# A change to a kernel

A Trainium2 kernel in Tile for eight cores. Each change is traced through the code before it is run; then its result is given, and at the end why.

## The inputs

From the reference program:

~~~python
D_MODEL = 1024
BATCH = 1
SEQ = 1024
DEPTH = 2
CHUNK = 64
EPS = 1e-6
NEG = -1e30
TINY = 1e-30
N_BRANCH = 3
BR_WIDTH = D_MODEL // 2
A_HEADS = 4
A_DK = BR_WIDTH // A_HEADS
A_DV = BR_WIDTH // A_HEADS
B_HEADS = 8
B_KV_HEADS = 2
B_HD = BR_WIDTH // B_HEADS
B_GROUP = B_HEADS // B_KV_HEADS
B_ROT = B_HD // 4
ROPE_THETA = 500000.0
WINDOW = 128
WIN_PREV_CHUNKS = WINDOW // CHUNK - 1
C_HEADS = 4
C_DK = BR_WIDTH // C_HEADS
C_DV = BR_WIDTH // C_HEADS
CONV_W = 4
SPLIT_SIZES = (
    A_HEADS * A_DK, A_HEADS * A_DK, A_HEADS * A_DV, BR_WIDTH,
    B_HEADS * B_HD, B_KV_HEADS * B_HD, B_KV_HEADS * B_HD, BR_WIDTH,
    2 * C_HEADS * C_DK, C_HEADS * C_DV, 2 * C_HEADS, C_HEADS * C_DV, BR_WIDTH,
)
N_IN = sum(SPLIT_SIZES)
kernel_name = "hybrid_hgrn2_swa_mlstm_gated"
_drawn_inputs = setup_float32
def setup_float32(seed: int = 0) -> dict:
    key = jax.random.key(0)
    ks = jax.random.split(key, 16)
    f32 = jnp.float32
    nrm = lambda k, shp, sc: jax.random.normal(k, shp, f32) * sc
    f_bias = jnp.broadcast_to(jnp.linspace(3.0, 6.0, C_HEADS, dtype=f32), (DEPTH, C_HEADS))
    mlstm_gate_b = jnp.concatenate([nrm(ks[8], (DEPTH, C_HEADS), 0.1),
                                    f_bias + nrm(ks[9], (DEPTH, C_HEADS), 0.1)], axis=-1)
    return {
        "x": nrm(ks[0], (BATCH, SEQ, D_MODEL), 1.0),
        "norm_g": 1.0 + nrm(ks[1], (DEPTH, D_MODEL), 0.02),
        "w_in": nrm(ks[2], (DEPTH, D_MODEL, N_IN), D_MODEL ** -0.5),
        "conv_w": nrm(ks[3], (DEPTH, CONV_W, 2 * C_HEADS * C_DK), CONV_W ** -0.5),
        "conv_b": nrm(ks[4], (DEPTH, 2 * C_HEADS * C_DK), 0.01),
        "hgrn_lb": nrm(ks[5], (DEPTH, A_HEADS * A_DK), 0.5),
        "hgrn_norm_g": 1.0 + nrm(ks[6], (DEPTH, A_DV), 0.02),
        "attn_sinks": nrm(ks[7], (DEPTH, B_HEADS), 0.5),
        "mlstm_gate_b": mlstm_gate_b,
        "mlstm_norm_g": 1.0 + nrm(ks[10], (DEPTH, C_HEADS * C_DV), 0.02),
        "w_mg": nrm(ks[11], (DEPTH, D_MODEL, N_BRANCH * D_MODEL), D_MODEL ** -0.5),
        "b_mg": nrm(ks[12], (DEPTH, N_BRANCH * D_MODEL), 0.01),
        "w_br": nrm(ks[13], (DEPTH, N_BRANCH, BR_WIDTH, D_MODEL), BR_WIDTH ** -0.5),
        "w_out": nrm(ks[14], (DEPTH, D_MODEL, D_MODEL), D_MODEL ** -0.5),
        "final_g": 1.0 + nrm(ks[15], (D_MODEL,), 0.02),
    }
def setup_float32(seed=0):
    import zlib
    import numpy as np
    out = dict(_drawn_inputs(seed))
    spreads = {}
    factors = {'norm_g': 3.284,
     'conv_b': 32.382,
     'hgrn_lb': 3.288,
     'hgrn_norm_g': 6.184,
     'attn_sinks': 64.0,
     'mlstm_norm_g': 8.0,
     'b_mg': 8.0,
     'final_g': 8.196}
    for name, (base, spread) in spreads.items():
        noise = np.random.default_rng([zlib.crc32(name.encode()), seed]).standard_normal(out[name].shape)
        drawn = base * np.exp(spread * noise) if base else spread * noise
        out[name] = __import__('jax').numpy.asarray(drawn.astype(out[name].dtype))
    for name, factor in factors.items():
        out[name] = (out[name] * factor).astype(out[name].dtype)
    return out
def setup_inputs():
    return {k: jnp.asarray(v).astype(jnp.bfloat16) for k, v in setup_float32(0).items()}
~~~

## The kernel

This version passes the check below. Parts that the changes do not touch are left out, as marked.

~~~python
import math
import numpy as np
import ml_dtypes
from concourse import mybir, bass
bf = mybir.dt.bfloat16
f32 = mybir.dt.float32
u8 = mybir.dt.uint8
AF = mybir.ActivationFunctionType
ALU = mybir.AluOpType
ALL = [list(range(8))]
EPS = 1e-6
DK = 128
LN_C = math.log(0.25 * DK ** -0.5)
DEPTH = 2
def input_shard_spec():
    return {"x": (None, ("core_a", "core_b", "hbm"), None)}
def _tables():
    n = np.arange(128)
    s, t = n[:, None], n[None, :]
    bfl = ml_dtypes.bfloat16
    ident = np.eye(128, dtype=np.float32)
    tri = (s <= t).astype(np.float32)
# ... lines 23 to 41 left out
    def lev(L):
        return ((s // (2 * L) == t // (2 * L)) & (s % (2 * L) < L) & (t % (2 * L) >= L)).astype(np.uint8)
# ... lines 44 to 48 left out
    m.append(np.eye(128, dtype=np.uint8))
# ... lines 50 to 52 left out
def kernel(tc, ins, outs):
    nc = tc.nc
    V, S, G, T = nc.vector, nc.scalar, nc.gpsimd, nc.tensor
# ... lines 56 to 59 left out
    cf_d = nc.inline_tensor(cf_np, name="tab_cf")
# ... lines 61 to 63 left out
    s4 = (pid // 4) * 4
    h128 = hd * 128
    p128 = pid * 128
    from contextlib import ExitStack
    with ExitStack() as st:
        con = st.enter_context(tc.sbuf_pool(name="con", bufs=1))
        wp = st.enter_context(tc.sbuf_pool(name="wp", bufs=1))
        act = st.enter_context(tc.sbuf_pool(name="act", bufs=1))
        wk = st.enter_context(tc.sbuf_pool(name="wk", bufs=2))
        ps = st.enter_context(tc.psum_pool(name="ps", bufs=1))
        def pp(name, shape=(128, 512), dt=f32):
            return ps.tile(list(shape), dt, name=name, tag="p", bufs=3)
        def pm(name, shape=(128, 512), dt=f32):
            return ps.tile(list(shape), dt, name=name, tag="m", bufs=5)
        def tb2(name, own=False):
            return wk.tile([128, 512], bf, name=name, bufs=1) if own else wk.tile([128, 512], bf, name=name, tag="b1", bufs=6)
        def tf4(name):
            return wk.tile([128, 512], f32, name=name, tag="f2", bufs=6)
        def blk(ap, b):
            return ap[:, b * 128:(b + 1) * 128]
        ld = nc.sync.dma_start
        st.enter_context(tc.manual_schedule(engines={mybir.EngineType.SP}))
        xb = con.tile([128, 1024], bf, name="xb")
        ld(out=xb[:], in_=ins["x"][0])
        prn = con.tile([16, 128], bf, name="prn")
        ld(out=prn[:], in_=ins["norm_g"][:, :].rearrange("l (k p) -> (l k) p", p=128))
        cft = con.tile([128, 384], f32, name="cft")
        selo = con.tile([8, 512], f32, name="selo")
        ld(out=cft[:, 0:128], in_=cf_d[:, 0:128])
        cbt = con.tile([128, 384], bf, name="cbt")
        ld(out=cbt[:], in_=cb_d[:, :])
        identf, trif, onesf = cft[:, 0:128], cft[:, 128:256], cft[:, 256:384]
        ident, neg, rot = cbt[:, 0:128], cbt[:, 128:256], cbt[:, 256:384]
        wf_, wa_, wc_, wb_, wg_ = [], [], [], [], []
        def win_alloc():
            wf_.append(wp.tile([128, 8, 640], bf, name="wf"))
            wa_.append(wp.tile([128, 8, 256], bf, name="wa"))
            wc_.append(wp.tile([128, 8, 384], bf, name="wc"))
            wb_.append(wp.tile([128, 8, 130], bf, name="wb"))
            wg_.append(wp.tile([128, 8, 384], bf, name="wg"))
        win_alloc()
        def lw(l, dst, off, n):
            ld(out=dst, in_=ins["w_in"][l].rearrange("(k p) n -> p k n", p=128)[:, :, bass.ds(off, n)])
        kv = (pid // 4) * 64
        def win_first(l):
            lw(l, wf_[l][:, :, 0:128], h128 + 512, 128)
            lw(l, wb_[l][:, :, 0:64], kv + 2688, 64)
            lw(l, wb_[l][:, :, 64:128], pid * 64 + 2816, 64)
            lw(l, wb_[l][:, :, 128:129], hd + 4864, 1)
            lw(l, wb_[l][:, :, 129:130], hd + 4868, 1)
        def win_rest(l):
            lw(l, wf_[l][:, :, 128:256], h128, 128)
            lw(l, wa_[l][:, :, 0:128], h128 + 1024, 128)
            lw(l, wa_[l][:, :, 128:256], h128 + 1536, 128)
            lw(l, wf_[l][:, :, 256:384], h128 + 3328 + 512, 128)
            lw(l, wf_[l][:, :, 384:512], h128 + 3328, 128)
            lw(l, wf_[l][:, :, 512:576], pid * 64 + 2048, 64)
            lw(l, wf_[l][:, :, 576:640], kv + 2560, 64)
            lw(l, wc_[l][:, :, 0:128], h128 + 4352, 128)
            lw(l, wc_[l][:, :, 128:256], h128 + 5384, 128)
            lw(l, wc_[l][:, :, 256:384], h128 + 4872, 128)
        def load_mg(l):
            g = ins["w_mg"][l].rearrange("(k p) n -> p k n", p=128)
            for b in range(3):
                ld(out=wg_[l][:, :, 128 * b:128 * b + 128], in_=g[:, :, bass.ds(p128 + 1024 * b, 128)])
        def load_br(l):
            out = []
            w = ins["w_br"][l].rearrange("b (k p) n -> b p k n", p=128)
            for b in (1, 0, 2):
                t = wp.tile([128, 4, 1024], bf, name=f"wbr{b}")
                ld(out=t[:], in_=w[b])
                out.append(t)
            return [out[1], out[0], out[2]]
        def load_out(l):
            out = []
            w = ins["w_out"][l].rearrange("(k p) n -> p k n", p=128)
            for j in range(2):
                t = wp.tile([128, 8, 512], bf, name=f"wo{j}")
                ld(out=t[:], in_=w[:, :, 512 * j:512 * j + 512])
                out.append(t)
            return out
        win_first(0)
        NR = 28
        prow = con.tile([NR, 128], bf, name="prow")
        sinkb = con.tile([128, 2], bf, name="sinkb")
        gbb = con.tile([128, 2, 2], bf, name="gbb")
        hm = con.tile([128, 1], f32, name="hm")
        cbrow = con.tile([1, 2, 2, 128], bf, name="cbrow")
        cs = con.tile([128, 2048], bf, name="cs")
        cosT, sinT = cs[:, 0:1024], cs[:, 1024:2048]
        mkt = con.tile([128, 448], u8, name="mkt")
        def load_params():
            la = S.dma_start
            la(out=prow[0:8, :], in_=ins["conv_w"][:, :, bass.ds(h128 + 512, 128)].rearrange("l t p -> (l t) p"))
            la(out=prow[8:16, :], in_=ins["conv_w"][:, :, bass.ds(h128, 128)].rearrange("l t p -> (l t) p"))
            la(out=prow[22:28, :], in_=ins["b_mg"][:, :].rearrange("l (b n) -> (l b) n", b=3)[:, bass.ds(p128, 128)])
            la(out=prow[16:18, :], in_=ins["hgrn_lb"][:, bass.ds(h128, 128)])
            la(out=prow[18:20, :], in_=ins["hgrn_norm_g"][:, :])
            la(out=prow[20:22, :], in_=ins["mlstm_norm_g"][:, bass.ds(h128, 128)])
            for l in range(2):
                la(out=gbb[:, l, 0:1], in_=ins["mlstm_gate_b"][l][bass.ds(hd, 1)].partition_broadcast(128))
                la(out=gbb[:, l, 1:2], in_=ins["mlstm_gate_b"][l][bass.ds(hd + 4, 1)].partition_broadcast(128))
                la(out=sinkb[:, l:l + 1], in_=ins["attn_sinks"][l][bass.ds(pid, 1)].partition_broadcast(128))
            la(out=hm[:], in_=hm_d[bass.ds(pid, 1), :].rearrange("a b -> (a b)").partition_broadcast(128))
            la(out=cbrow[:, 0], in_=ins["conv_b"][:, bass.ds(h128 + 512, 128)].unsqueeze(0))
            la(out=cbrow[:, 1], in_=ins["conv_b"][:, bass.ds(h128, 128)].unsqueeze(0))
            la(out=cft[:, 128:384], in_=cf_d[:, 128:384])
            la(out=selo[:], in_=cf_d[0:8, bass.ds(s4 * 128 + 384, 512)])
        onesb = con.tile([128, 512], bf, name="onesb")
        V.memset(onesb[:], 1.0)
        mhalf = con.tile([128, 4], f32, name="mhalf")
        V.memset(mhalf[:], -0.5)
        usend = act.tile([128, 8, 2, 128], bf, name="usend")
        G.memset(usend[:], 0.0)
        gn = con.tile([128, 16], f32, name="gn")
        def rms(x):
            junk = wk.tile([128, 1024], bf, name="junk", tag="b2", bufs=4)
            ss = wk.tile([128, 2], f32, name="ssx")
            for i in range(2):
                sq = S.activation(junk[:, 512 * i:512 * i + 512], x[:, 512 * i:512 * i + 512], AF.Square, scale=1.0 / 32,
                                  accum_out=ss[:, i:i + 1])
            V.tensor_scalar(out=ss[:, 0:1], in0=ss[:, 0:1], scalar1=ss[:, 1:2], scalar2=EPS, op0=ALU.add, op1=ALU.add)
            rs = wk.tile([128, 1], f32, name="rsx")
            G.tensor_tensor(out=rs[:], in0=ss[:, 0:1], in1=mhalf[:, 0:1], op=ALU.pow)
            return rs, sq
        def gather(l, xin):
            rs, sq = rms(xin[:])
            hh = [tf4("hh"), tf4("hh")]
            mine = [act.tile([128, 4, 128], bf, name=f"mine{i}") for i in range(2)]
            every = [act.tile([128, 8, 4, 128], bf, name=f"every{i}") for i in range(2)]
            V.tensor_scalar(out=hh[0][:], in0=xin[:, 0:512], scalar1=rs[:], scalar2=None, op0=ALU.mult)
            S.activation(hh[1][:], xin[:, 512:1024], AF.Copy, scale=rs[:])
            if l == 0:
                pn_ = pm("pgn", (128, 16), bf)
                T.transpose(pn_[:], prn[:], ident[0:16, 0:16])
                V.tensor_copy(gn[:], pn_[:])
            for i in range(2):
                ph = pm("ph", (128, 4, 128))
                for k in range(4):
                    T.transpose(ph[:, k, :], blk(hh[i], k), identf)
                V.tensor_tensor(out=mine[i][:], in0=ph[:],
                                in1=gn[:, 8 * l + 4 * i:8 * l + 4 * i + 4].unsqueeze(2).to_broadcast([128, 4, 128]), op=ALU.mult)
            with tc.collective(replica_groups=ALL, shared_outs=[every[0][:], every[1][:]], sems=2) as cc:
                for i in range(2):
                    inc = cc.remote_dma_broadcast_einops(every[i][:], mine[i][:], remote_sem=cc.sems[i],
                                                         repeat="R p k t -> S p R k t")
                for i in range(2):
                    cc.wait_inc(cc.sems[i], inc, acquire=[every[i][:]])
            return mine, every, sq
        def a2a(dst, src):
            with tc.collective(replica_groups=ALL, shared_outs=[dst[:]], sems=1) as cc:
                (r,) = cc.sems
                inc = cc.remote_dma_broadcast_einops(dst[:], src[:], remote_sem=r, rearrange="R p S c t -> S p R c t")
                cc.wait_inc(r, inc, acquire=[dst[:]])
        mine, every, sq = gather(0, xb)
        with tc.issue_after(sq.ins if hasattr(sq, "ins") else sq):
            load_params()
        V.tensor_copy(wf_[0][0:1, 0, 128:129], mine[1][0:1, 3, 0:1])
        win_rest(0)
        load_mg(0)
        ld(out=cs[:], in_=cs_d[:, :])
        ld(out=mkt[:], in_=mk_d[:, :])
        wbr = load_br(0)
        wo = load_out(0)
        pc = con.tile([128, NR], f32, name="pc")
        gh = con.tile([128, 2, 2], f32, name="gh")
        lb = con.tile([128, 2], f32, name="lb")
        dl = con.tile([128, 1], f32, name="dl")
        c1 = con.tile([128, 2], f32, name="c1")
        rr = con.tile([128, 2], f32, name="rr")
        c1s = con.tile([128, 2], f32, name="c1s")
        c1n = con.tile([128, 2], f32, name="c1n")
        bmh = con.tile([128, 6], f32, name="bmh")
        sink = con.tile([128, 2], f32, name="sink")
        gb = con.tile([128, 2, 2], f32, name="gb")
        def prep():
            p = pm("ppar", (128, NR), bf)
            T.transpose(p[:], prow[:], ident[0:NR, 0:NR])
            V.tensor_copy(pc[:], p[:])
            V.tensor_scalar(out=gh[:, 0, :], in0=pc[:, 18:20], scalar1=0.5, scalar2=None, op0=ALU.mult)
            V.tensor_scalar(out=gh[:, 1, :], in0=pc[:, 20:22], scalar1=0.25, scalar2=None, op0=ALU.mult)
            V.tensor_scalar(out=bmh[:], in0=pc[:, 22:28], scalar1=0.5, scalar2=None, op0=ALU.mult)
            V.memset(lb[:], 0.0)
            V.tensor_tensor(out=dl[:], in0=pc[:, 17:18], in1=pc[:, 16:17], op=ALU.subtract)
            S.activation(dl[:], dl[:], AF.Tanh, scale=0.5)
            V.tensor_scalar(out=lb[:, 1:2], in0=dl[:], scalar1=0.5, scalar2=0.5, op0=ALU.mult, op1=ALU.add)
            V.tensor_scalar(out=c1[:], in0=lb[:], scalar1=-0.5, scalar2=0.5, op0=ALU.mult, op1=ALU.add)
            V.tensor_scalar(out=c1[:], in0=c1[:], scalar1=1e-12, scalar2=None, op0=ALU.max)
            V.reciprocal(rr[:], c1[:])
            V.tensor_tensor(out=rr[:], in0=rr[:], in1=lb[:], op=ALU.mult)
            V.tensor_scalar(out=rr[:], in0=rr[:], scalar1=1.0, scalar2=None, op0=ALU.add)
            V.tensor_scalar(out=c1s[:], in0=c1[:], scalar1=0.5 * DK ** -0.5, scalar2=None, op0=ALU.mult)
            V.tensor_scalar(out=c1n[:], in0=c1s[:], scalar1=-1.0, scalar2=None, op0=ALU.mult)
            V.tensor_copy(sink[:], sinkb[:])
            V.tensor_copy(gb[:], gbb[:])
        t8 = lambda nm, n=8: wk.tile([128, n], f32, name=nm)
        def layer(l, mine, every, xin, wbr, wo):
            wf, wa, wc, wb, wg = wf_[l], wa_[l], wc_[l], wb_[l], wg_[l]
            def ev(sl, k):
                return every[k // 4][:, sl, k % 4, :]
            own = bass.ds(s4, 4)
            def fm(c0, name, sl=None):
                p = pp(name)
                for k in range(8):
                    T.matmul(p[:], lhsT=wf[:, k, c0:c0 + 128], rhs=ev(own if sl is None else sl, k),
                             start=(k == 0), stop=(k == 7))
                return p
            pf = fm(0, "pf")
            bv = wk.tile([128, 8, 64], bf, name="bv", bufs=1)
            zb = wk.tile([128, 8, 64], bf, name="zb", bufs=1)
            tzb = wk.tile([128, 8, 64], bf, name="tzb", tag="b1", bufs=6)
            ig, fgt = t8("ig"), t8("fgt")
            pvs = []
            for t0, n in ((0, 3), (3, 3), (6, 2)):
                pv = pm("pvs", (128, 3, 130))
                for i in range(n):
                    for k in range(8):
                        T.matmul(pv[:, i, :], lhsT=ev(t0 + i, k), rhs=wb[:, k, :], start=(k == 0), stop=(k == 7))
                pvs.append((t0, n, pv))
            if l == 0:
                prep()
            diag = wk.tile([128, 8, 128], bf, name="diag", bufs=1)
            V.tensor_tensor(out=diag[:].rearrange("p (j t) c -> p j t c", j=2),
                            in0=ident.unsqueeze(1).unsqueeze(1).to_broadcast([128, 2, 4, 128]),
                            in1=pc[:, 0:16].rearrange("p (j l t) -> p j l t", j=2, l=2)[:, :, l, :].unsqueeze(3).to_broadcast([128, 2, 4, 128]), op=ALU.mult)
            c1c, rc, c1sc, c1nc = c1[:, l:l + 1], rr[:, l:l + 1], c1s[:, l:l + 1], c1n[:, l:l + 1]
            sg = tf4("sg")
            S.activation(sg[:], pf[:], AF.Tanh, scale=0.5)
            y = tf4("y")
            V.tensor_scalar(out=y[:], in0=sg[:], scalar1=rc, scalar2=2.0 ** -60, op0=ALU.add, op1=ALU.max)
            mc = tf4("mc")
            G.tensor_scalar(out=mc[:], in0=y[:], scalar1=2.0 ** -50, scalar2=math.log(1e-30) - math.log(0.5 * 2.0 ** -60),
                            op0=ALU.is_lt, op1=ALU.mult)
            for t0, n, pv in pvs:
                sl = slice(t0, t0 + n)
                V.tensor_scalar(out=fgt[:, sl], in0=pv[:, 0:n, 129], scalar1=gb[:, l, 1:2], scalar2=None, op0=ALU.add)
                V.tensor_scalar(out=ig[:, sl], in0=pv[:, 0:n, 128], scalar1=gb[:, l, 0:1], scalar2=None, op0=ALU.add)
                S.activation(tzb[:, sl], pv[:, 0:n, 64:128], AF.Tanh, scale=0.5)
                S.copy(bv[:, sl], pv[:, 0:n, 0:64])
                V.scalar_tensor_tensor(out=zb[:, sl], in0=tzb[:, sl], scalar=1.0, in1=pv[:, 0:n, 64:128],
                                       op0=ALU.add, op1=ALU.mult)
            ax, ex, ls, lf = t8("ax"), t8("ex"), t8("ls"), t8("lf")
            V.scalar_tensor_tensor(out=ax[:], in0=fgt[:], scalar=-1.0, in1=fgt[:], op0=ALU.mult, op1=ALU.max)
            S.activation(ex[:], ax[:], AF.Exp, scale=-1.0)
            pq = fm(128, "pq")
            tq = tb2("tq")
            S.activation(tq[:], pq[:], AF.Tanh, scale=0.5)
            S.activation(ls[:], ex[:], AF.Ln, bias=1.0)
            lg = tf4("lg")
            S.activation(lg[:], y[:], AF.Ln, scale=c1c)
            V.scalar_tensor_tensor(out=lf[:], in0=fgt[:], scalar=0.0, in1=ls[:], op0=ALU.min, op1=ALU.subtract)
            kk, q = tb2("kk", True), tb2("q", True)
            V.scalar_tensor_tensor(out=q[:], in0=tq[:], scalar=1.0, in1=pq[:], op0=ALU.add, op1=ALU.mult)
            vva = wk.tile([128, 4, 128], bf, name="vva", bufs=1)
            tza = wk.tile([128, 4, 128], bf, name="tza", tag="b1", bufs=6)
            zsa = wk.tile([128, 4, 128], bf, name="zsa", bufs=1)
            for t2 in range(2):
                pv = pp("pva", (128, 2, 256))
                for i in range(2):
                    for k in range(8):
                        T.matmul(pv[:, i, :], lhsT=ev(bass.ds(s4 + (2 * t2 + i), 1), k), rhs=wa[:, k, :],
                                 start=(k == 0), stop=(k == 7))
                sl = slice(2 * t2, 2 * t2 + 2)
                S.copy(vva[:, sl], pv[:, :, 0:128])
                S.activation(tza[:, sl], pv[:, :, 128:256], AF.Tanh, scale=0.5)
                V.scalar_tensor_tensor(out=zsa[:, sl], in0=tza[:, sl], scalar=1.0, in1=pv[:, :, 128:256],
                                       op0=ALU.add, op1=ALU.mult)
            pF = pm("pF", (128, 16))
            T.matmul(pF[:, 0:8], lhsT=trif, rhs=lf[:], start=True, stop=True)
            T.matmul(pF[:, 8:16], lhsT=onesf, rhs=lf[:], start=True, stop=True)
            Fs = t8("Fs", 16)
            V.tensor_copy(Fs[:], pF[:])
# ... lines 336 to 341 left out
            V.tensor_scalar(out=kk[:], in0=sg[:], scalar1=c1nc, scalar2=c1sc, op0=ALU.mult, op1=ALU.add)
            cum = tf4("cum")
            for b in range(4):
                V.tensor_tensor_scan(out=blk(cum, b), data0=blk(lg, b), data1=blk(mc, b), initial=0.0,
                                     op0=ALU.add, op1=ALU.add)
            pj = [None, None]
            xp = [wk.tile([128, 516], bf, name=f"xp{j}", bufs=1) for j in range(2)]
            phalo = pm("phalo", (128, 2, 4))
            pj[0] = fm(256, "pjk")
            S.copy(xp[0][:, 4:516], pj[0][:])
            pa = pm("pa", (8, 128))
            T.transpose(pa[:], a[:], identf)
            aT = wk.tile([8, 128], f32, name="aT")
            V.tensor_copy(aT[:], pa[:])
            lm = wk.tile([8, 128], f32, name="lm")
            V.tensor_tensor_scan(out=lm[:], data0=aT[:], data1=aT[:], initial=0.0, op0=ALU.max, op1=ALU.max)
            pj[1] = fm(384, "pjq")
            S.copy(xp[1][:, 4:516], pj[1][:])
            for j in range(2):
                for k in range(8):
                    T.matmul(phalo[:, j, :], lhsT=wf[:, k, 256 + 128 * j:384 + 128 * j], rhs=every[k // 4][:, 3, k % 4, 124:128],
                             start=(k == 0), stop=(k == 7))
                V.tensor_scalar(out=xp[j][:, 0:4], in0=phalo[:, j, :], scalar1=hm[:], scalar2=None, op0=ALU.mult)
            pr = pm("pr", (1, 8))
            T.matmul(pr[:], lhsT=lm[:, 127:128], rhs=identf[0:8, 0:8], start=True, stop=True)
            mrow = wk.tile([1, 8], f32, name="mrow")
            V.tensor_copy(mrow[:], pr[:])
            grow = wk.tile([1, 9], f32, name="grow")
            V.memset(grow[:], 0.0)
            V.tensor_tensor_scan(out=grow[:, 1:9], data0=mrow[:], data1=mrow[:], initial=0.0, op0=ALU.max, op1=ALU.max)
            qkc = []
            def conv(j):
                pcv = pp("pcv")
                for t in range(4):
                    T.matmul(pcv[:], lhsT=diag[:, 4 * j + t, :], rhs=xp[j][:, 1 + t:513 + t], start=(t == 0), stop=False)
                T.matmul(pcv[:], lhsT=cbrow[0:1, j, l, :], rhs=onesb[0:1, :], start=False, stop=True)
                th = tb2("th")
                S.activation(th[:], pcv[:], AF.Tanh, scale=0.5)
                r = tb2(f"qk{j}", True)
                V.scalar_tensor_tensor(out=r[:], in0=th[:], scalar=1.0, in1=pcv[:], op0=ALU.add, op1=ALU.mult)
                qkc.append(r)
            conv(0)
            pg2 = pm("pg2", (128, 16))
            T.matmul(pg2[0:8, 9:10], lhsT=grow[:, 0:8], rhs=onesf[0:1, 0:1], start=True, stop=True)
            T.matmul(pg2[:, 0:9], lhsT=onesf[0:1, :], rhs=grow[:], start=True, stop=True)
            Gb = t8("Gb", 10)
            V.tensor_copy(Gb[:, 0:9], pg2[:, 0:9])
            V.tensor_copy(Gb[0:8, 9:10], pg2[0:8, 9:10])
            ng8 = wk.tile([8, 128], f32, name="ng8")
            V.tensor_scalar(out=ng8[:], in0=lm[:], scalar1=Gb[0:8, 9:10], scalar2=-1.0, op0=ALU.max, op1=ALU.mult)
            conv(1)
            pn = pm("pn", (128, 8))
            T.transpose(pn[:], ng8[:], identf[0:8, 0:8])
            Q = wk.tile([128, 5, 8], f32, name="Q")
            V.tensor_tensor(out=Q[:, 0], in0=pn[:], in1=Fc[:], op=ALU.subtract)
            V.tensor_scalar(out=Q[:, 0], in0=Q[:, 0], scalar1=85.0, scalar2=None, op0=ALU.min)
            V.tensor_scalar(out=Q[:, 3], in0=a[:], scalar1=LN_C, scalar2=None, op0=ALU.add)
            V.tensor_tensor(out=Q[:, 1], in0=Q[:, 3], in1=Gb[:, 1:9], op=ALU.subtract)
            V.tensor_tensor(out=Q[:, 2], in0=Gb[:, 0:8], in1=Gb[:, 1:9], op=ALU.subtract)
            V.tensor_copy(Q[:, 4], Gb[:, 0:8])
            O = wk.tile([128, 5, 4], f32, name="O")
            V.tensor_copy(O[:], Q[:, :, bass.ds(s4, 4)])
            E4 = wk.tile([128, 4, 4], f32, name="E4")
# ... lines 405 to 419 left out
            rq = wk.tile([128, 1024], bf, name="rq", tag="b2", bufs=4)
            bk = wk.tile([64, 1024], bf, name="bk", bufs=1)
# ... lines 422 to 434 left out
            bvo = wk.tile([128, 8, 64], bf, name="bvo", bufs=1)
# ... lines 436 to 438 left out
            sst = act.tile([128, 260], bf, name="sst")
            sloc = wk.tile([128, 4, 128], f32, name="sloc", bufs=1)
            pk = pm("pka", (128, 4, 128), bf)
            for b in range(4):
                T.transpose(pk[:, b, :], blk(kh, b), ident)
            khT = wk.tile([128, 4, 128], bf, name="khT", tag="b1", bufs=6)
            S.copy(khT[:], pk[:])
            pu = pm("pua", (128, 4, 128))
            for b in range(4):
                T.matmul(pu[:, b, :], lhsT=khT[:, b, :], rhs=vva[:, b, :], start=True, stop=True)
            V.tensor_copy(sloc[:, 0], pu[:, 0])
            for b in range(1, 4):
                V.scalar_tensor_tensor(out=sloc[:, b], in0=sloc[:, b - 1], scalar=dec[:, b:b + 1], in1=pu[:, b],
                                       op0=ALU.mult, op1=ALU.add)
            V.tensor_copy(sst[:, 0:128], sloc[:, 3])
            vvc = wk.tile([128, 4, 130], bf, name="vvc", bufs=1)
            V.memset(vvc[:, :, 128:130], 1.0)
            tzo = wk.tile([128, 4, 256], bf, name="tzo", tag="f2", bufs=6)
            zsc = wk.tile([128, 4, 128], bf, name="zsc", bufs=1)
            for i in range(4):
                pv = pp("pvc", (128, 384))
                for k in range(8):
                    T.matmul(pv[:], lhsT=ev(bass.ds(s4 + i, 1), k), rhs=wc[:, k, :], start=(k == 0), stop=(k == 7))
                S.copy(vvc[:, i, 0:128], pv[:, 0:128])
                S.activation(tzo[:, i, :], pv[:, 128:384], AF.Tanh, scale=0.5)
                V.scalar_tensor_tensor(out=zsc[:, i, :], in0=tzo[:, i, 0:128], scalar=1.0, in1=pv[:, 128:256],
                                       op0=ALU.add, op1=ALU.mult)
            V.scalar_tensor_tensor(out=zsc[:], in0=tzo[:, :, 128:256], scalar=1.0, in1=zsc[:], op0=ALU.add, op1=ALU.mult)
            ck, cq = qkc
            pkc = pm("pkc", (128, 4, 128), bf)
            for b in range(4):
                T.transpose(pkc[:, b, :], blk(ck, b), ident)
            kw = wk.tile([128, 4, 128], bf, name="kw", tag="b1", bufs=6)
            V.tensor_tensor(out=kw[:], in0=pkc[:], in1=we.unsqueeze(2).to_broadcast([128, 4, 128]), op=ALU.mult)
            cloc = wk.tile([128, 4, 130], f32, name="cloc", bufs=1)
            for b in range(4):
# ... lines 475 to 484 left out
            sall = act.tile([128, 8, 260], bf, name="sall", tag="ur")
            with tc.collective(replica_groups=ALL, shared_outs=[sall[:]], sems=1) as cc:
                (r,) = cc.sems
                inc = cc.remote_dma_broadcast_einops(sall[:], sst[:], remote_sem=r, repeat="R p f -> S p R f")
                cc.wait_inc(r, inc, acquire=[sall[:]])
            NG = pm("NG")
            for b in range(4):
# ... lines 492 to 495 left out
            NM = tf4("NM")
            V.tensor_tensor(out=NM[:].rearrange("p (b t) -> p b t", b=4), in0=NG[:].rearrange("p (b t) -> p b t", b=4),
                            in1=neg.unsqueeze(1).to_broadcast([128, 4, 128]), op=ALU.add)
            D = tb2("D")
# ... lines 500 to 504 left out
            Pc = wk.tile([128, 4, 128], bf, name="Pc", bufs=1)
            V.tensor_tensor(out=Pc[:].rearrange("p b t -> p (b t)"), in0=pS[:], in1=D[:], op=ALU.mult)
            V.tensor_tensor(out=Eb[:], in0=Eb[:], in1=cq[:], op=ALU.mult)
            tgs = act.tile([128, 8, 3, 128], bf, name="tgs")
            def gates(hf, b):
                pg = pp("pg")
                for k in range(8):
                    T.matmul(pg[:], lhsT=wg[:, k, 128 * b:128 * b + 128], rhs=ev(slice(4 * hf, 4 * hf + 4), k),
                             start=(k == 0), stop=(k == 7))
                S.activation(tgs[:, 4 * hf:4 * hf + 4, b, :], pg[:].rearrange("p (r t) -> p r t", r=4), AF.Tanh,
                             scale=0.5, bias=bmh[:, 3 * l + b:3 * l + b + 1])
            Pbs = []
            mx, den, es = t8("mx"), t8("den"), t8("es")
            Pb = wk.tile([128, 8, 128], bf, name="Pb", tag="b2", bufs=4)
# ... lines 519 to 545 left out
            X = {}
            def level(L):
                def hv(t):
                    return t[:].rearrange("p (b two l) -> p b two l", two=2, l=L)
# ... lines 550 to 563 left out
            PT = wk.tile([128, 8, 128], bf, name="PT", tag="b2", bufs=4)
# ... lines 565 to 573 left out
            ub = wk.tile([128, 8, 2, 64], bf, name="ub", tag="b2", bufs=4)
# ... lines 575 to 578 left out
            P = wk.tile([128, 4, 128], bf, name="P", bufs=1)
# ... lines 580 to 591 left out
            usb = act.tile([128, 8, 1, 128], bf, name="usb")
# ... lines 593 to 596 left out
            ubr = act.tile([128, 8, 1, 128], bf, name="ubr")
# ... lines 598 to 600 left out
            tgr = act.tile([128, 8, 3, 128], bf, name="tgr")
            a2a(tgr, tgs)
            qf = wk.tile([128, 256], bf, name="qf", bufs=1)
# ... lines 604 to 632 left out
            sin = wk.tile([128, 258], f32, name="sin", bufs=1)
            V.tensor_scalar(out=sin[:], in0=sall[:, bass.ds(hd, 1), 0:258].rearrange("p a f -> p (a f)"),
                            scalar1=hm[:], scalar2=None, op0=ALU.mult)
            Sa = wk.tile([128, 4, 128], bf, name="Sa", bufs=1)
            Sc = wk.tile([128, 4, 130], bf, name="Sc", bufs=1)
# ... lines 638 to 653 left out
            junk = wk.tile([128, 128], bf, name="junk8")
# ... lines 655 to 668 left out
            uc = wk.tile([128, 4, 128], bf, name="uc", tag="b1", bufs=6)
# ... lines 670 to 676 left out
            ua = wk.tile([128, 4, 128], bf, name="ua", tag="b1", bufs=6)
# ... lines 678 to 685 left out
            urecv = act.tile([128, 8, 2, 128], bf, name="urecv", tag="ur")
            a2a(urecv, usend)
            V.tensor_copy(ubr[64:128, 0:7:2], ubr[64:128, 1:8:2])
            mT = [wk.tile([128, 4, 128], bf, name=f"mT{i}", bufs=1) for i in range(2)]
            prods = {}
            def branch(b, hf):
                pr_ = wk.tile([128, 4, 128], bf, name="prod", tag="b1", bufs=6)
                pb = pp("pbr")
                for m in range(4):
                    for k in range(4):
                        rhs = ubr[:, 2 * k, 0, :] if b == 1 else urecv[:, bass.ds(s4 + k, 1), b // 2, :]
                        c = (4 * hf + m) * 128
                        T.matmul(blk(pb, m), lhsT=wbr[b][:, k, c:c + 128], rhs=rhs, start=(k == 0), stop=(k == 3))
                V.scalar_tensor_tensor(out=pr_[:], in0=tgr[:, 4 * hf:4 * hf + 4, b, :], scalar=1.0,
                                       in1=pb[:].rearrange("p (m t) -> p m t", m=4), op0=ALU.add, op1=ALU.mult)
                prods[b, hf] = pr_
# ... lines 702 to 708 left out
            xn = act.tile([128, 1024], f32, name="xn") if l == 0 else xin
            pos = [pm("pout") for n in range(2)]
            for hf in range(2):
                for n in range(2):
# ... lines 713 to 715 left out
            for n in range(2):
                V.scalar_tensor_tensor(out=xn[:, n * 512:(n + 1) * 512], in0=pos[n][:], scalar=0.5,
                                       in1=xin[:, n * 512:(n + 1) * 512], op0=ALU.mult, op1=ALU.add)
            return xn
        xin = layer(0, mine, every, xb, wbr, wo)
        win_alloc()
        win_first(1)
        win_rest(1)
        mine, every, _ = gather(1, xin)
        G.tensor_copy(wg_[1][0:1, 0, 0:1], every[1][0:1, 7, 3, 0:1])
        load_mg(1)
        wbr = load_br(1)
        wo = load_out(1)
        xin = layer(1, mine, every, xin, wbr, wo)
        fg = wk.tile([128, 1024], bf, name="fg", tag="b2", bufs=4)
        ld(out=fg[:], in_=ins["final_g"][:].partition_broadcast(128))
        rs, _ = rms(xin[:])
        yo = [act.tile([128, 512], bf, name=f"mine{i}") for i in range(2)]
        yall = [act.tile([128, 8, 512], bf, name=f"every{i}") for i in range(2)]
        for i in range(2):
            h = slice(512 * i, 512 * i + 512)
            V.scalar_tensor_tensor(out=yo[i][:], in0=xin[:, h], scalar=rs[:], in1=fg[:, h], op0=ALU.mult, op1=ALU.mult)
        with tc.collective(replica_groups=ALL, shared_outs=[yall[0][:], yall[1][:]], sems=2) as cc:
            for i in range(2):
                inc = cc.remote_dma_broadcast_einops(yall[i][:], yo[i][:], remote_sem=cc.sems[i], repeat="R p f -> S p R f")
            for i in range(2):
                cc.wait_inc(cc.sems[i], inc, acquire=[yall[i][:]])
        for i in range(2):
            ld(out=outs[0][0].rearrange("(r p) (c d) -> c p r d", p=128, c=2)[i], in_=yall[i][:])
~~~

## The check

Each version is built for the chip and then run in the instruction-level simulator with its race detector on. The run must end, and the outputs must be finite and agree with the reference within bounds. A version can fail by a data race, a semaphore race, a deadlock, NaN or inf, wrong values, a read of memory that it has not written, or a refusal by the build. The simulator fills memory that was never written with NaN and refuses most reads of bytes that still belong to an earlier tile. Tile gives a tile its slot at its first write; tiles of one tag take their slots in the order in which the code first writes them, while other ready work may be reordered; a deadlock over slots is found when the kernel is built. The race detector takes semaphore waits and drains, with what follows from them, as order. Queue order serves between TensorE's matmuls and transposes, except in the row-tile case below; on another engine it does not order a compute instruction's write after an earlier compute instruction's read, whatever the distance. It also counts as data races, when nothing orders them, two engines on one PSUM bank and 32-partition quadrant, reads included; two matmuls from different row tiles of one tiling mode into one bank and quadrant; and two Pool instructions in which different Q7 cores both read or both write the same 16 partitions, the cores being counted from each operand's start partition. A wait on an engine's compute instruction covers its earlier compute instructions. Most reads of SBUF or PSUM bytes last written under another tensor's name are refused, padding included.

## Change 1, to the kernel above

~~~diff
--- before.py
+++ after.py
@@ -78,7 +78,7 @@
         def tb2(name, own=False):
             return wk.tile([128, 512], bf, name=name, bufs=1) if own else wk.tile([128, 512], bf, name=name, tag="b1", bufs=6)
         def tf4(name):
-            return wk.tile([128, 512], f32, name=name, tag="f2", bufs=6)
+            return wk.tile([128, 512], f32, name=name, tag="f2", bufs=7)
         def blk(ap, b):
             return ap[:, b * 128:(b + 1) * 128]
         ld = nc.sync.dma_start
@@ -87,12 +87,14 @@
         ld(out=xb[:], in_=ins["x"][0])
         prn = con.tile([16, 128], bf, name="prn")
         ld(out=prn[:], in_=ins["norm_g"][:, :].rearrange("l (k p) -> (l k) p", p=128))
-        cft = con.tile([128, 384], f32, name="cft")
+        cft = con.tile([128, 256], f32, name="cft")
         selo = con.tile([8, 512], f32, name="selo")
         ld(out=cft[:, 0:128], in_=cf_d[:, 0:128])
         cbt = con.tile([128, 384], bf, name="cbt")
         ld(out=cbt[:], in_=cb_d[:, :])
-        identf, trif, onesf = cft[:, 0:128], cft[:, 128:256], cft[:, 256:384]
+        identf, trif = cft[:, 0:128], cft[:, 128:256]
+        onesf = con.tile([128, 128], f32, name="onesf")
+        V.memset(onesf[:], 1.0)
         ident, neg, rot = cbt[:, 0:128], cbt[:, 128:256], cbt[:, 256:384]
         wf_, wa_, wc_, wb_, wg_ = [], [], [], [], []
         def win_alloc():
@@ -143,12 +145,11 @@
                 out.append(t)
             return out
         win_first(0)
-        NR = 28
+        NR = 32
         prow = con.tile([NR, 128], bf, name="prow")
         sinkb = con.tile([128, 2], bf, name="sinkb")
         gbb = con.tile([128, 2, 2], bf, name="gbb")
         hm = con.tile([128, 1], f32, name="hm")
-        cbrow = con.tile([1, 2, 2, 128], bf, name="cbrow")
         cs = con.tile([128, 2048], bf, name="cs")
         cosT, sinT = cs[:, 0:1024], cs[:, 1024:2048]
         mkt = con.tile([128, 448], u8, name="mkt")
@@ -165,12 +166,10 @@
                 la(out=gbb[:, l, 1:2], in_=ins["mlstm_gate_b"][l][bass.ds(hd + 4, 1)].partition_broadcast(128))
                 la(out=sinkb[:, l:l + 1], in_=ins["attn_sinks"][l][bass.ds(pid, 1)].partition_broadcast(128))
             la(out=hm[:], in_=hm_d[bass.ds(pid, 1), :].rearrange("a b -> (a b)").partition_broadcast(128))
-            la(out=cbrow[:, 0], in_=ins["conv_b"][:, bass.ds(h128 + 512, 128)].unsqueeze(0))
-            la(out=cbrow[:, 1], in_=ins["conv_b"][:, bass.ds(h128, 128)].unsqueeze(0))
-            la(out=cft[:, 128:384], in_=cf_d[:, 128:384])
+            la(out=prow[28:30, :], in_=ins["conv_b"][:, bass.ds(h128 + 512, 128)])
+            la(out=prow[30:32, :], in_=ins["conv_b"][:, bass.ds(h128, 128)])
+            la(out=cft[:, 128:256], in_=cf_d[:, 128:256])
             la(out=selo[:], in_=cf_d[0:8, bass.ds(s4 * 128 + 384, 512)])
-        onesb = con.tile([128, 512], bf, name="onesb")
-        V.memset(onesb[:], 1.0)
         mhalf = con.tile([128, 4], f32, name="mhalf")
         V.memset(mhalf[:], -0.5)
         usend = act.tile([128, 8, 2, 128], bf, name="usend")
@@ -187,27 +186,35 @@
             G.tensor_tensor(out=rs[:], in0=ss[:, 0:1], in1=mhalf[:, 0:1], op=ALU.pow)
             return rs, sq
         def gather(l, xin):
+            NQ = 4
             rs, sq = rms(xin[:])
-            hh = [tf4("hh"), tf4("hh")]
-            mine = [act.tile([128, 4, 128], bf, name=f"mine{i}") for i in range(2)]
-            every = [act.tile([128, 8, 4, 128], bf, name=f"every{i}") for i in range(2)]
-            V.tensor_scalar(out=hh[0][:], in0=xin[:, 0:512], scalar1=rs[:], scalar2=None, op0=ALU.mult)
-            S.activation(hh[1][:], xin[:, 512:1024], AF.Copy, scale=rs[:])
+            mine = [act.tile([128, 2, 128], bf, name=f"mine{i}") for i in range(NQ)]
+            every = [act.tile([128, 8, 2, 128], bf, name=f"every{i}") for i in range(NQ)]
             if l == 0:
                 pn_ = pm("pgn", (128, 16), bf)
                 T.transpose(pn_[:], prn[:], ident[0:16, 0:16])
                 V.tensor_copy(gn[:], pn_[:])
+            xg = []
             for i in range(2):
-                ph = pm("ph", (128, 4, 128))
+                ph = pm("ph", (128, 4, 128), bf if l == 0 else f32)
                 for k in range(4):
-                    T.transpose(ph[:, k, :], blk(hh[i], k), identf)
-                V.tensor_tensor(out=mine[i][:], in0=ph[:],
+                    T.transpose(ph[:, k, :], blk(xin, 4 * i + k), ident if l == 0 else identf)
+                xg.append(tf4("xg"))
+                V.tensor_tensor(out=xg[i][:].rearrange("p (k t) -> p k t", k=4), in0=ph[:],
                                 in1=gn[:, 8 * l + 4 * i:8 * l + 4 * i + 4].unsqueeze(2).to_broadcast([128, 4, 128]), op=ALU.mult)
-            with tc.collective(replica_groups=ALL, shared_outs=[every[0][:], every[1][:]], sems=2) as cc:
-                for i in range(2):
+            dg = wk.tile([128, 128], f32, name="dg", bufs=1)
+            V.tensor_scalar(out=dg[:], in0=identf, scalar1=rs[:], scalar2=None, op0=ALU.mult)
+            prs = pm("prs", (128, 128))
+            T.matmul(prs[:], lhsT=onesf[:], rhs=dg[:], start=True, stop=True)
+            for i in range(NQ):
+                o = (i % 2) * 256
+                V.tensor_tensor(out=mine[i][:], in0=xg[i // 2][:, o:o + 256].rearrange("p (k t) -> p k t", k=2),
+                                in1=prs[:].unsqueeze(1).to_broadcast([128, 2, 128]), op=ALU.mult)
+            with tc.collective(replica_groups=ALL, shared_outs=[e[:] for e in every], sems=NQ) as cc:
+                for i in range(NQ):
                     inc = cc.remote_dma_broadcast_einops(every[i][:], mine[i][:], remote_sem=cc.sems[i],
                                                          repeat="R p k t -> S p R k t")
-                for i in range(2):
+                for i in range(NQ):
                     cc.wait_inc(cc.sems[i], inc, acquire=[every[i][:]])
             return mine, every, sq
         def a2a(dst, src):
@@ -218,7 +225,7 @@
         mine, every, sq = gather(0, xb)
         with tc.issue_after(sq.ins if hasattr(sq, "ins") else sq):
             load_params()
-        V.tensor_copy(wf_[0][0:1, 0, 128:129], mine[1][0:1, 3, 0:1])
+        V.tensor_copy(wf_[0][0:1, 0, 128:129], mine[3][0:1, 1, 0:1])
         win_rest(0)
         load_mg(0)
         ld(out=cs[:], in_=cs_d[:, :])
@@ -260,7 +267,7 @@
         def layer(l, mine, every, xin, wbr, wo):
             wf, wa, wc, wb, wg = wf_[l], wa_[l], wc_[l], wb_[l], wg_[l]
             def ev(sl, k):
-                return every[k // 4][:, sl, k % 4, :]
+                return every[k // 2][:, sl, k % 2, :]
             own = bass.ds(s4, 4)
             def fm(c0, name, sl=None):
                 p = pp(name)
@@ -268,7 +275,11 @@
                     T.matmul(p[:], lhsT=wf[:, k, c0:c0 + 128], rhs=ev(own if sl is None else sl, k),
                              start=(k == 0), stop=(k == 7))
                 return p
-            pf = fm(0, "pf")
+            pf, pq, pjk = pp("pf"), pp("pq"), pp("pjk")
+            for kq in range(4):
+                for p, c0 in ((pf, 0), (pq, 128), (pjk, 256)):
+                    for k in (2 * kq, 2 * kq + 1):
+                        T.matmul(p[:], lhsT=wf[:, k, c0:c0 + 128], rhs=ev(own, k), start=(k == 0), stop=(k == 7))
             bv = wk.tile([128, 8, 64], bf, name="bv", bufs=1)
             zb = wk.tile([128, 8, 64], bf, name="zb", bufs=1)
             tzb = wk.tile([128, 8, 64], bf, name="tzb", tag="b1", bufs=6)
@@ -282,10 +293,6 @@
                 pvs.append((t0, n, pv))
             if l == 0:
                 prep()
-            diag = wk.tile([128, 8, 128], bf, name="diag", bufs=1)
-            V.tensor_tensor(out=diag[:].rearrange("p (j t) c -> p j t c", j=2),
-                            in0=ident.unsqueeze(1).unsqueeze(1).to_broadcast([128, 2, 4, 128]),
-                            in1=pc[:, 0:16].rearrange("p (j l t) -> p j l t", j=2, l=2)[:, :, l, :].unsqueeze(3).to_broadcast([128, 2, 4, 128]), op=ALU.mult)
             c1c, rc, c1sc, c1nc = c1[:, l:l + 1], rr[:, l:l + 1], c1s[:, l:l + 1], c1n[:, l:l + 1]
             sg = tf4("sg")
             S.activation(sg[:], pf[:], AF.Tanh, scale=0.5)
@@ -305,7 +312,6 @@
             ax, ex, ls, lf = t8("ax"), t8("ex"), t8("ls"), t8("lf")
             V.scalar_tensor_tensor(out=ax[:], in0=fgt[:], scalar=-1.0, in1=fgt[:], op0=ALU.mult, op1=ALU.max)
             S.activation(ex[:], ax[:], AF.Exp, scale=-1.0)
-            pq = fm(128, "pq")
             tq = tb2("tq")
             S.activation(tq[:], pq[:], AF.Tanh, scale=0.5)
             S.activation(ls[:], ex[:], AF.Ln, bias=1.0)
@@ -347,7 +353,7 @@
             pj = [None, None]
             xp = [wk.tile([128, 516], bf, name=f"xp{j}", bufs=1) for j in range(2)]
             phalo = pm("phalo", (128, 2, 4))
-            pj[0] = fm(256, "pjk")
+            pj[0] = pjk
             S.copy(xp[0][:, 4:516], pj[0][:])
             pa = pm("pa", (8, 128))
             T.transpose(pa[:], a[:], identf)
@@ -359,7 +365,7 @@
             S.copy(xp[1][:, 4:516], pj[1][:])
             for j in range(2):
                 for k in range(8):
-                    T.matmul(phalo[:, j, :], lhsT=wf[:, k, 256 + 128 * j:384 + 128 * j], rhs=every[k // 4][:, 3, k % 4, 124:128],
+                    T.matmul(phalo[:, j, :], lhsT=wf[:, k, 256 + 128 * j:384 + 128 * j], rhs=every[k // 2][:, 3, k % 2, 124:128],
                              start=(k == 0), stop=(k == 7))
                 V.tensor_scalar(out=xp[j][:, 0:4], in0=phalo[:, j, :], scalar1=hm[:], scalar2=None, op0=ALU.mult)
             pr = pm("pr", (1, 8))
@@ -371,14 +377,18 @@
             V.tensor_tensor_scan(out=grow[:, 1:9], data0=mrow[:], data1=mrow[:], initial=0.0, op0=ALU.max, op1=ALU.max)
             qkc = []
             def conv(j):
-                pcv = pp("pcv")
-                for t in range(4):
-                    T.matmul(pcv[:], lhsT=diag[:, 4 * j + t, :], rhs=xp[j][:, 1 + t:513 + t], start=(t == 0), stop=False)
-                T.matmul(pcv[:], lhsT=cbrow[0:1, j, l, :], rhs=onesb[0:1, :], start=False, stop=True)
+                E = (V, G)[j]
+                cw = pc[:, 8 * j + 4 * l:8 * j + 4 * l + 4]
+                acc = tf4("cacc")
+                E.tensor_scalar(out=acc[:], in0=xp[j][:, 1:513], scalar1=cw[:, 0:1], scalar2=pc[:, 28 + 2 * j + l:29 + 2 * j + l],
+                                op0=ALU.mult, op1=ALU.add)
+                for t in range(1, 4):
+                    E.scalar_tensor_tensor(out=acc[:], in0=xp[j][:, 1 + t:513 + t], scalar=cw[:, t:t + 1], in1=acc[:],
+                                           op0=ALU.mult, op1=ALU.add)
                 th = tb2("th")
-                S.activation(th[:], pcv[:], AF.Tanh, scale=0.5)
+                S.activation(th[:], acc[:], AF.Tanh, scale=0.5)
                 r = tb2(f"qk{j}", True)
-                V.scalar_tensor_tensor(out=r[:], in0=th[:], scalar=1.0, in1=pcv[:], op0=ALU.add, op1=ALU.mult)
+                E.scalar_tensor_tensor(out=r[:], in0=th[:], scalar=1.0, in1=acc[:], op0=ALU.add, op1=ALU.mult)
                 qkc.append(r)
             conv(0)
             pg2 = pm("pg2", (128, 16))
@@ -453,7 +463,7 @@
             V.tensor_copy(sst[:, 0:128], sloc[:, 3])
             vvc = wk.tile([128, 4, 130], bf, name="vvc", bufs=1)
             V.memset(vvc[:, :, 128:130], 1.0)
-            tzo = wk.tile([128, 4, 256], bf, name="tzo", tag="f2", bufs=6)
+            tzo = wk.tile([128, 4, 256], bf, name="tzo", tag="f2", bufs=7)
             zsc = wk.tile([128, 4, 128], bf, name="zsc", bufs=1)
             for i in range(4):
                 pv = pp("pvc", (128, 384))
@@ -722,7 +732,7 @@
         win_first(1)
         win_rest(1)
         mine, every, _ = gather(1, xin)
-        G.tensor_copy(wg_[1][0:1, 0, 0:1], every[1][0:1, 7, 3, 0:1])
+        G.tensor_copy(wg_[1][0:1, 0, 0:1], every[3][0:1, 7, 1, 0:1])
         load_mg(1)
         wbr = load_br(1)
         wo = load_out(1)
@@ -730,15 +740,15 @@
         fg = wk.tile([128, 1024], bf, name="fg", tag="b2", bufs=4)
         ld(out=fg[:], in_=ins["final_g"][:].partition_broadcast(128))
         rs, _ = rms(xin[:])
-        yo = [act.tile([128, 512], bf, name=f"mine{i}") for i in range(2)]
-        yall = [act.tile([128, 8, 512], bf, name=f"every{i}") for i in range(2)]
-        for i in range(2):
-            h = slice(512 * i, 512 * i + 512)
+        yo = [act.tile([128, 256], bf, name=f"mine{i}") for i in range(4)]
+        yall = [act.tile([128, 8, 256], bf, name=f"every{i}") for i in range(4)]
+        for i in range(4):
+            h = slice(256 * i, 256 * i + 256)
             V.scalar_tensor_tensor(out=yo[i][:], in0=xin[:, h], scalar=rs[:], in1=fg[:, h], op0=ALU.mult, op1=ALU.mult)
-        with tc.collective(replica_groups=ALL, shared_outs=[yall[0][:], yall[1][:]], sems=2) as cc:
-            for i in range(2):
+        with tc.collective(replica_groups=ALL, shared_outs=[e[:] for e in yall], sems=4) as cc:
+            for i in range(4):
                 inc = cc.remote_dma_broadcast_einops(yall[i][:], yo[i][:], remote_sem=cc.sems[i], repeat="R p f -> S p R f")
-            for i in range(2):
+            for i in range(4):
                 cc.wait_inc(cc.sems[i], inc, acquire=[yall[i][:]])
-        for i in range(2):
-            ld(out=outs[0][0].rearrange("(r p) (c d) -> c p r d", p=128, c=2)[i], in_=yall[i][:])
+        for i in range(4):
+            ld(out=outs[0][0].rearrange("(r p) (c d) -> c p r d", p=128, c=4)[i], in_=yall[i][:])
~~~

### Trace

1. Hunks in order.
 - `tf4`: tag "f2" goes from 6 to 7 slots of 2048 bytes.
 - `cft` shrinks to 256 columns; `onesf` becomes its own f32 tile with a Vector memset.
 - `NR` 28 to 32; `cbrow` and `onesb` go; two conv_b DMAs land in `prow[28:32]`; the `cft` table load narrows to 128:256.
 - `gather`: four `mine` and `every` tiles of half width, raw transposes, `xg` in "f2", new `dg`, new PSUM tile `prs` in tag "m", four semaphores.
 - Token copies from `mine[3]` and `every[3]`; `ev` and `phalo` index by `k // 2`, `k % 2`.
 - `pf`, `pq`, `pjk` are interleaved in tag "p"; `diag` goes.
 - `conv` moves from TensorE to Vector (j=0) and Pool (j=1), with `cacc` in "f2".
 - `tzo` states bufs=7.
 - The final broadcast uses four pieces with c=4.

2. Space. Added per partition: 2048 (seventh slot), 512 (`dg`), 512 (`onesf`), 16 (`pc`). Removed: 512 (`cft`), 1024 (`cbrow`), 1024 (`onesb`), 2048 (`diag`). `mine` is 4 x 512 against 2 x 1024, and `every` 4 x 4096 against 2 x 8192. The balance is about 1.5 KiB less, padding aside.

3. `onesf`: who writes it, and is each use well formed? `V.memset(onesf[:], 1.0)` fills it before `gather(0, xb)`. Uses are `lhsT=onesf[:]`, `onesf[0:1, 0:1]`, `onesf[0:1, :]`, and the unchanged `T.matmul(pF[:, 8:16], lhsT=onesf, rhs=lf[:], ...)`. The last formerly received an AP slice of `cft` and now receives the tile itself, without `[:]`. The other printed operands are APs. Whether the matmul builder takes a bare tile is not settled by any printed line. If taken, it is the full 128 x 128 tile of ones, the intended operand. This stays an open build risk.

4. Removed names. `cbrow`, `diag` and `onesb` have their only printed uses in the old `conv`. The printed lines show no survivor; left-out lines are not guessed at.

5. Parameters. `prow` has rows 0:8, 8:16, 16:18, 18:20, 20:22, 22:28, and now 28:30 and 30:32, so all 32 rows are written before `T.transpose(p[:], prow[:], ident[0:NR, 0:NR])`. `p` is (128, 32) bf16, a contiguous even run, so the Trainium skill's pairing of 2-byte transpose output puts each element in its place. Bias column 28+2j+l: j=0,l=0 is 28 (offset h128+512, layer 0); j=1,l=1 is 31 (offset h128, layer 1). Old `cbrow[:, j, l]` held the same values. Closed.

6. Gather arithmetic, l=0. `xb` is bf16, `ident` is bf16 and `ph` is bf16, so the transpose dtype agrees; four blocks take 1024 bytes of one bank. For l=1, `xn`, `identf` and `ph` are all f32, 2048 bytes, exactly one bank. `gn` is written from `pn_` before its first read. `xg` is channel-major x times g.
 `dg` is identity times `rs` per row, so `onesf.T @ dg` gives `prs[p, t] = rs[t]` on every partition. The token index lies on the free axis of `xg`, so the product is the old normalised value transposed. Is `prs` a second PSUM input? `xg` is SBUF, so the instruction has one. `identf` arrives through the separate `cft[:, 0:128]` load on SP, ahead of all this.

7. Quarter indices. i=0: `xg[0]` 0:256, channel blocks 0,1. i=1: 256:512, blocks 2,3. i=3: `xg[1]` 256:512, blocks 6,7. Reads: k=0 is `every[0]` 0; k=3 is `every[1]` 1; k=7 is `every[3]` 1. `phalo` uses the same map. Token `mine[3][0:1, 1, 0:1]` is in bounds, as is `every[3][0:1, 7, 1, 0:1]`.

8. Semaphores. Each of four broadcasts has `cc.sems[i]`, and each wait names the same one. All pieces have one shape, so the last `inc` fits every wait. No two in-flight pieces share a count.

9. Do the three interleaved accumulations clear each other? `pf`, `pq` and `pjk` are distinct "p" tiles, padded to separate banks. Each starts only at k=0 and stops at k=7. The skill's PSUM page bounds a `first_mm` clear to its own bank, so the sums survive.
 Slots: the three fill tag "p". `pva` trip 0 can take the slot freed by the `sg` read of `pf`; trip 1 can take the slot freed once `tq` and `q` have read `pq`. Both readers stand earlier in code than `pva`. `pjk` is read by `S.copy(xp[0]...)`, and `pjq` can reuse a `pva` slot. `pvs` lives in "m", so no cycle forms.

10. Does waiting for `pq` weights form a cycle? Columns 128:256 and 256:384 come from `win_rest`, gated by the Vector write of `wf_[0][0:1, 0, 128:129]`, which needs only `mine[3]`. That is written before any layer matmul. The DMA then overwrites the token cell. It ends there.

11. Tag "m" in gather: `pgn`, two `ph`, `prs` make four of five, all read inside gather. Later, three `pvs` plus `ppar` make four. `pcv` never belonged to this tag.

12. Tag "f2": `xg0, xg1, sg, y, mc, lg, cum` fill seven. The first `cacc` takes a slot of a dead `xg`, the second likewise; both die inside `conv`. Slots come from a free pool, so the short-lived pair returns before `tzo` and `NM`. Later left-out users cannot be counted, but every printed predecessor of `cacc` is read before it except perhaps `cum`.

13. Convolution values. At t, `xp[j][:, 1+t:513+t]` times weight column 8j+4l+t. j=1,l=1,t=3 uses column 15 and 4:516, inside 516. The bias enters once, at t=0. f32 accumulation replaces f32 PSUM accumulation of the same bf16 products, so values agree up to rounding. `xp` is fully written (0:4 by `phalo`, 4:516 by the copies) before `conv`.

14. Is the Pool form legal? `acc`, `xp`, `pc`, `th` and `r` are all SBUF, which matters because the skill bars GpSimd from PSUM; the old `pcv` input is gone. Both pointer scalars are f32. All operands start at partition 0, so each Q7 core rereads its own 16 partitions, and Tile waits order successive `acc` updates. The Trainium skill does not say whether Pool takes `scalar_tensor_tensor`; no printed line forbids it.

15. Output: `yo[i]` covers columns 256i to 256i+255, and c=4 gives d=256. `yall` [128, 8, 256] matches the view [p, r, d], and the tile sizes equal those of `mine{i}` and `every{i}`.

16. Weighing. No certain fault follows from the printed lines. The riskiest new access is the Pool chain on `cacc`, closed for ordering and memory by SBUF operands at partition 0 under Tile's waits. Open build risks are the bare `lhsT=onesf` and the Pool opcode. The forecast is a pass, with a build refusal as the chief alternative.

Verdict before the run: it passes the check (chance of passing: 64 in 100).

### Result

The version was refused by the build.

~~~text
ValueError: I-536: Engine Pool is invalid for TensorScalarPtr instruction. Must be DVE. A scalar_tensor_tensor runs only on the Vector engine (DVE), and the compiler refuses the program. Use nc.vector.scalar_tensor_tensor
~~~

## Why change 1 failed

Another version passed the same check. Against the failing version:

~~~diff
--- before.py
+++ after.py
@@ -382,13 +382,17 @@
                 acc = tf4("cacc")
                 E.tensor_scalar(out=acc[:], in0=xp[j][:, 1:513], scalar1=cw[:, 0:1], scalar2=pc[:, 28 + 2 * j + l:29 + 2 * j + l],
                                 op0=ALU.mult, op1=ALU.add)
-                for t in range(1, 4):
-                    E.scalar_tensor_tensor(out=acc[:], in0=xp[j][:, 1 + t:513 + t], scalar=cw[:, t:t + 1], in1=acc[:],
+                if j:
+                    tap = tf4("tap")
+                    G.tensor_scalar(out=tap[:], in0=xp[j][:, 2:514], scalar1=cw[:, 1:2], scalar2=None, op0=ALU.mult)
+                    G.tensor_tensor(out=acc[:], in0=acc[:], in1=tap[:], op=ALU.add)
+                for t in range(1 + j, 4):
+                    V.scalar_tensor_tensor(out=acc[:], in0=xp[j][:, 1 + t:513 + t], scalar=cw[:, t:t + 1], in1=acc[:],
                                            op0=ALU.mult, op1=ALU.add)
                 th = tb2("th")
                 S.activation(th[:], acc[:], AF.Tanh, scale=0.5)
                 r = tb2(f"qk{j}", True)
-                E.scalar_tensor_tensor(out=r[:], in0=th[:], scalar=1.0, in1=acc[:], op0=ALU.add, op1=ALU.mult)
+                V.scalar_tensor_tensor(out=r[:], in0=th[:], scalar=1.0, in1=acc[:], op0=ALU.add, op1=ALU.mult)
                 qkc.append(r)
             conv(0)
             pg2 = pm("pg2", (128, 16))
~~~

The new `conv` picks its engine with `E = (V, G)[j]`, so at `conv(1)` every `E.` call goes to Pool. The first, `E.tensor_scalar(...)`, is not the form the message names. The next is `E.scalar_tensor_tensor(out=acc[:], in0=xp[j][:, 1 + t:513 + t], ...)` in the loop over t = 1, 2, 3, and a fourth such call on Pool writes `r`. The rule comes from the message: a `scalar_tensor_tensor` runs only on the Vector engine. The message calls the instruction TensorScalarPtr; that it is the t = 1 call of layer 0 is likely, since it comes first, but nothing printed ties the message's label I-536 to a line of the code. Operand memory plays no part: all operands are SBUF.

The passing version writes `V.scalar_tensor_tensor` for the remaining taps and for `r`. For j = 1 it builds tap 1 on Pool from `G.tensor_scalar` into a new `tap` tile plus `G.tensor_tensor` with `ALU.add`, and starts the Vector loop at `range(1 + j, 4)`, so taps 0 to 3 are each counted once. This cures the fault: no forbidden instruction is left on Pool, and the sum is the same up to rounding.

On a chip. The build refuses this version, so no program exists and nothing reaches a chip.

The trace in hindsight. Step 14 reached the right line and then let it go. It checked that operands are SBUF and start at partition 0, and on whether Pool takes `scalar_tensor_tensor` it wrote that "no printed line forbids it". That treated the lack of a printed ban as permission, and step 16 ranked the opcode as one of two open build risks under a forecast of a pass. The printed code gave a warning: every `scalar_tensor_tensor` shown in the passing kernel is issued on `V`, while its printed `G` arithmetic is `tensor_tensor`, `tensor_scalar`, `tensor_copy` and `memset`. The change made the first printed use on Pool.

The bare `lhsT=onesf` of steps 3 and 16 stays in the passing version, as the repair does not touch it, so it was no fault. Step 12 left `cum` as "except perhaps"; the passing version adds one more "f2" tile, `tap`, and still builds with seven slots.

To carry over. When a change moves an instruction to Pool, check the opcode itself as well as operand memory and partitions: by this message `scalar_tensor_tensor` builds only on the Vector engine, while `tensor_scalar` and `tensor_tensor` built on Pool here.
